# A change to a kernel

A Trainium2 kernel in raw Bass. Each change is traced through the code before it is run; then its result is given, and at the end why.

## The inputs

From the reference program:

~~~python
D_MODEL = 1024
BATCH = 1
SEQ = 256
DEPTH = 2
DEC_BATCH = 8
DEC_SEQ = 8
PAST_LEN = 256
PAGE_SIZE = 128
N_EVEN = (DEPTH + 1) // 2
N_ODD = DEPTH // 2
A_HEADS = 8
A_KV_HEADS = 2
A_HEAD_DIM = D_MODEL // 16
A_WIDTH = A_HEADS * A_HEAD_DIM
ROT_DIM = A_HEAD_DIM // 4
ROPE_THETA = 500000.0
IDX_HEADS = 4
IDX_DIM = A_HEAD_DIM
TOPK_MAX = 256
Q_BLOCK = 128
RET_HEADS = 4
RET_HEAD_DIM = D_MODEL // 8
RET_WIDTH = RET_HEADS * RET_HEAD_DIM
RET_THETA = 10000.0
RET_CHUNK = 128
D_RNN = D_MODEL
RG_BLOCKS = 8
RG_BLOCK_W = D_RNN // RG_BLOCKS
CONV_W = 4
RG_C = 8.0
D_FF = 128 * ((8 * D_MODEL // 3 + 127) // 128)
EPS = 1e-6
N_MOD = 9
EVEN_SIZES = (A_WIDTH, A_KV_HEADS * A_HEAD_DIM, A_KV_HEADS * A_HEAD_DIM, IDX_HEADS * IDX_DIM, IDX_HEADS, IDX_DIM,
              RET_WIDTH, RET_WIDTH, RET_WIDTH, RET_WIDTH)
P_EVEN = sum(EVEN_SIZES)
kernel_name = 'hybrid_dsa_retention_rglru_step'
~~~

The reference program's inputs, by name, type and shape:

~~~text
x_prompt: float32 [1, 256, 1024]
x_sample: float32 [8, 8, 1024]
cache_k: float32 [1, 20, 128, 2, 64]
cache_v: float32 [1, 20, 128, 2, 64]
cache_kidx: float32 [1, 20, 128, 64]
state_ret: float32 [1, 8, 4, 128, 128]
state_conv: float32 [1, 8, 3, 1024]
state_rglru: float32 [1, 8, 1024]
page_table: int32 [8, 2]
c_prompt: float32 [1, 1024]
c_sample: float32 [8, 1024]
w_ada: float32 [2, 1024, 9216]
b_ada: float32 [2, 9216]
g_pre: float32 [2, 3, 1024]
g_post: float32 [2, 3, 1024]
w_ffn_gate: float32 [2, 2, 1024, 2816]
w_ffn_up: float32 [2, 2, 1024, 2816]
w_ffn_down: float32 [2, 2, 2816, 1024]
w_in_even: float32 [1, 1024, 3140]
w_out_even: float32 [1, 1024, 1024]
w_in_odd: float32 [1, 1024, 2048]
w_out_odd: float32 [1, 1024, 1024]
conv_w: float32 [1, 4, 1024]
conv_b: float32 [1, 1024]
w_rg_a: float32 [1, 8, 128, 128]
b_rg_a: float32 [1, 1024]
w_rg_x: float32 [1, 8, 128, 128]
b_rg_x: float32 [1, 1024]
rg_lambda: float32 [1, 1024]
~~~

## The kernel

This version passes the check below. Parts that the changes do not touch are left out, as marked.

~~~python
from contextlib import ExitStack
import numpy as np
import concourse.bass as bass
from concourse import mybir
P = 128
F32 = mybir.dt.float32
F32R = mybir.dt.float32r
I32 = mybir.dt.int32
ALU = mybir.AluOpType
ACT = mybir.ActivationFunctionType
AX = mybir.AxisListType.X
D = 1024
KC = D // P
PTOK = 256
NB, NT = 8, 8
STOK = NB * NT
TOK = PTOK + STOK
NCOND = 1 + NB
FF = 2816
FC = FF // P
HFC = FC // 2
# ... lines 22 to 28 stand in the diff
PAGE = 128
N_PHYS = 20
HD = 64
NH, NKV = 8, 2
NR = NH // NKV
# ... lines 34 to 47 left out
B_V, B_WI = 8, 9
# ... lines 49 to 69 stand in the diff
        self.eng, self.sem, self.n = eng, sem, 0
    def did(self, ins):
        ins.then_inc(self.sem, 1)
        self.n += 1
        return self.n
    def wait(self, at=None):
        self.eng.wait_ge(self.sem, self.n if at is None else at)
# ... lines 77 to 84 left out
def row(ap3, i):
    if isinstance(i, int):
        return ap3[i]
    return ap3[bass.ds(i, 1), :, :].rearrange("o p n -> p (o n)")
def build(nc, t):
    with ExitStack() as ctx:
        sems = {}
        def sem(name):
            if name not in sems:
                sems[name] = ctx.enter_context(nc.semaphore(name))
            return sems[name]
        def sb(name, shape, dt=F32):
            return ctx.enter_context(nc.sbuf_tensor(name, shape, dt))
# ... lines 98 to 115 left out
        w_raw = sb("w_raw", [P, 2, 2048])
        w_hi = [sb(f"w_hi{s}", [P, 2048], F32R) for s in range(2)]
        w_lo = [sb(f"w_lo{s}", [P, 2048], F32R) for s in range(2)]
# ... lines 119 to 121 left out
        relu = rb("relu", [P, 2, 4 * P])
# ... lines 123 to 134 stand in the diff
        rstd = sb("rstd", [P, TOK])
        rms = sb("rms", [P, TOK])
        eps = sb("eps", [P, 1])
        sqacc = sb("sqacc", [P, TOK])
# ... lines 139 to 154 stand in the diff
        stack, pb = phase()
        mid_hi = pb("mid_hi", [P, FC, TOK], F32R)
        mid_lo = pb("mid_lo", [P, FC, TOK], F32R)
# ... lines 158 to 209 left out
        w_landed = [[sem(f"w_landed{s}{h}") for h in range(2)] for s in range(2)]
# ... lines 211 to 220 stand in the diff
        sil_ready = sem("sil_ready")
        gu_free = sem("gu_free")
        mid_high = sem("mid_high")
# ... lines 224 to 226 left out
        y_evac = sem("y_evac")
# ... lines 228 to 231 left out
        xmod_ready = sem("xmod_ready")
# ... lines 233 to 239 stand in the diff
        dve_step = sem("dve_step")
        act_step = sem("act_step")
        SUB = {"down0": 0, "even_out": 1, "down1": 2, "down2": 3, "odd_out": 4, "down3": 5}
        PREP = {"gate0": 0, "even_in": 1, "even_out": 2, "gate1": 3, "gate2": 4, "odd_in": 5,
                "odd_out": 6, "gate3": 7}
        PNORM = {"gate0": 0, "even_in": 1, "gate1": 2, "gate2": 3, "odd_in": 4, "gate3": 5}
        def scale_at(sub, k):
            return CH_L * (sub // 3) + (3 * (sub % 3) + 1) * KC + k
        def shift_at(sub, k):
            return CH_L * (sub // 3) + (3 * (sub % 3)) * KC + k
        def gate_at(sub, k):
# ... lines 251 to 266 stand in the diff
            return ap2.rearrange("p (b t) -> p b t", b=NB)
        p_evac = sem("p_evac")
        rope_mm = sem("rope_mm")
        rope_done = sem("rope_done")
        perm_in, rope_in = sem("perm_in"), sem("rope_in")
        even_in_dma = sem("even_in_dma")
        PB = 4
# ... lines 274 to 293 left out
        pt_done, pt_ready, pv_done, pv_out = sem("pt_done"), sem("pt_ready"), sem("pv_done"), sem("pv_out")
# ... lines 295 to 299 left out
        UNITS = [("p", qt, j) for qt in range(2) for j in range(NR)] + [("s", bh, 0) for bh in range(2)]
        N_PU = 2 * NR
        def unit_keys(u):
            kind, a, _ = UNITS[u]
# ... lines 304 to 307 left out
        def logit_banks(u):
            nk = unit_keys(u)
            if UNITS[u][0] == "p":
# ... lines 311 to 316 stand in the diff
            for dst, src in ((bias_p[:, :, :], t["bias_p"]), (bias_s[:, :], t["bias_s"]),
# ... lines 318 to 321 left out
                gp.dma_start(dst, src).then_inc(even_in_dma, 16)
            gp.dma_start(ones_h[:, :], t["ones_h"]).then_inc(perm_in, 16)
            gp.wait_ge(xn_ready, 8 * (PREP["even_in"] + 1))
# ... lines 325 to 349 left out
        def pe_even(pe, three_passes, w_half, both_blocks):
# ... lines 351 to 391 left out
            def after(b):
# ... lines 393 to 414 left out
                elif b == 19:
                    pe.wait_ge(weighed, 1)
                    for bh in range(2):
# ... lines 418 to 424 stand in the diff
                if b > 1:
# ... lines 426 to 866 left out
        xc_ready = sem("xc_ready")
        conv_ready = sem("conv_ready")
# ... lines 869 to 885 left out
            def tile(c):
                s, j = (base + c) % 2, c % 2
                pe.wait_ge(xc_ready, CR + c - 1)
                if c == 0:
                    both_blocks("odd_in", s, (0, 1), True).then_inc(w_used, 1)
                    return
                for h in range(2):
                    w_half(base + c, h)
                    for k in range(KC):
                        last = three_passes(ps[:, 2 * j + h, 0:TOK], s, (h * KC + k) * P, xn_hi[:, k, :],
                                            xn_lo[:, k, :], k == 0, k == KC - 1)
                    last.then_inc(half_used if h == 0 else w_used, 1)
# ... lines 898 to 1032 left out
        block = ctx.enter_context(nc.Block())
        @block.sync
        def _(sp_):
            def load_w(src, tile, n, width=2048):
                s = slot(n)
                for h, cols in enumerate(halves(width)):
# ... lines 1039 to 1109 stand in the diff
                        at_slot((W_BASE[stage] + j) % 2)
                        load_w(t["pj"], first_tile + 2 * i + j, W_BASE[stage] + 2 * i + j)
# ... lines 1112 to 1129 left out
        def _(pe):
            def three_passes(out, s, w_at, xhi, xlo, start, stop):
                hi = w_hi[s][:, w_at:w_at + P]
                pe.matmul(out, hi, xhi, start=start, stop=False)
                pe.matmul(out, hi, xlo, start=False, stop=False)
                return pe.matmul(out, w_lo[s][:, w_at:w_at + P], xhi, start=False, stop=stop)
            def w_half(n, h):
                pe.wait_ge(w_split, CR + 2 * n + h + 1)
            def both_blocks(stage, s, banks, signal_half=False):
                w_half(W_BASE[stage], 0)
                w_half(W_BASE[stage], 1)
                for k in range(KC):
                    pe.wait_ge(xn_ready, 8 * PREP[stage] + k + 1)
                    for b in range(2):
                        last = three_passes(ps[:, banks[b], 0:TOK], s, (b * KC + k) * P, xn_hi[:, k, :],
                                            xn_lo[:, k, :], k == 0, k == KC - 1)
# ... lines 1146 to 1175 stand in the diff
                    pe.wait_ge(sqx_ready, 8 * s + k + 1)
                    last = pe.matmul(ps[:, B_STAT, 0:TOK], ones_d[:, :], sqx[:, k, :],
                                     start=(k == 0), stop=(k == KC - 1))
                last.then_inc(stat_done, 1)
            def stat_y(stage):
                pe.wait_ge(y_evac, CR + 8 * (SUB[stage] + 1))
                pe.matmul(ps[:, B_STAT, 0:TOK], ones_d[:, :], sqacc[:, :], start=True, stop=True)\
                  .then_inc(stat_done, 1)
            def gate_up(ff):
                stage = f"gate{ff}"
# ... lines 1186 to 1193 stand in the diff
                        else:
                            for b in range(2):
                                w_half(n, b)
                                for k in range(KC):
# ... lines 1198 to 1230 stand in the diff
                        s = (W_BASE[stage] + j) % 2
                        if first and j == 0:
                            pe.wait_ge(y_evac, CR + 8 * SUB[stage])
                            both_blocks(stage, s, (0, 1), True).then_inc(w_used, 1)
                            continue
                        for b in range(2):
                            w_half(W_BASE[stage] + 2 * i + j, b)
                            q = 8 * SUB[stage] + 4 * i + 2 * j + b
                            pe.wait_ge(y_evac, CR + q - 1)
                            for k in range(KC):
                                last = three_passes(ps[:, b, 0:TOK], s, (b * KC + k) * P, xn_hi[:, k, :],
                                                    xn_lo[:, k, :], k == 0, k == KC - 1)
                            last.then_inc(half_used if b == 0 else w_used, 1)
# ... lines 1244 to 1258 stand in the diff
            down(0)
            stat_y("down0")
# ... lines 1261 to 1281 left out
        def _(act):
            def split_w(n, s, width=2048):
                act.wait_ge(w_used, CR + n - 1)
                for h, cols in enumerate(halves(width)):
                    act.wait_ge(w_landed[s][h], 16 * (half_of(n) + 1))
                    act.activation(w_hi[s][:, cols], w_raw[:, s, cols], ACT.Copy).then_inc(w_high, 1)
# ... lines 1288 to 1307 stand in the diff
                act.wait_ge(stat_done, s)
                act.activation(rms[:, :], ps[:, B_STAT, 0:TOK], ACT.Sqrt, bias=eps[:, 0:1]).then_inc(rms_ready, 1)
# ... lines 1310 to 1315 left out
            def modulate(prep):
                sub = PNORM[prep]
                act.wait_ge(coef_ready, 2 * sub + 1)
                for k in range(KC):
                    act.wait_ge(xr_ready, 8 * sub + k + 1)
                    steps.did(act.activation(f[:, k, 0:PTOK], f[:, k, 0:PTOK], ACT.Identity,
                                             scale=modT[:, scale_at(sub, k), 0:1],
                                             bias=modT[:, shift_at(sub, k), 0:1]))
                    steps.wait()
                    act.wait_ge(xmod_ready, 8 * sub + k + 1)
                    act.activation(xn_hi[:, k, :], f[:, k, :], ACT.Copy).then_inc(xn_high, 1)
            def gate_up(ff):
                stage = f"gate{ff}"
                def body(i, first=False):
                    for j in range(2):
                        n, p = W_BASE[stage] + 2 * i + j, FC * ff + 2 * i + j
# ... lines 1332 to 1348 stand in the diff
                               scale=gate_of(stage, m)[:, 0:1])
                act.activation(sq2[:, b, :], ps[:, b, 0:TOK], ACT.Square).then_inc(sq_ready, 1)
            def gate_of(stage, m):
                return at(modT, gate_at(SUB[stage], 0) + m)
# ... lines 1353 to 1359 stand in the diff
                            if not (last and ff == N_FFN - 1 and j == 3):
# ... lines 1361 to 1370 stand in the diff
            def out_projection(stage, done):
                act.wait_ge(coef_ready, 2 * SUB[stage] + 2)
                with act.Fori(0, 2) as i:
                    for j in range(2):
# ... lines 1375 to 1377 left out
                        leave(stage, 8 * SUB[stage] + 4 * i + 2 * j, 0, 4 * i + 2 * j)
# ... lines 1379 to 1403 stand in the diff
            gate_up(0)
# ... lines 1405 to 1408 left out
            root(3)
# ... lines 1410 to 1416 stand in the diff
            root(5)
# ... lines 1418 to 1444 left out
        def _(dve):
            def split_w(n, s, width=2048):
                for h, cols in enumerate(halves(width)):
# ... lines 1448 to 1483 stand in the diff
                dve.wait_ge(rms_ready, s)
                dve.reciprocal(rstd[:, :], rms[:, :]).then_inc(rstd_ready, 1)
                dve.wait_ge(rstd_ready, s)
            def add_residual(stage):
                def add(k):
                    steps.wait(marks[k])
                    dve.tensor_tensor(x[:, k, :], x[:, k, :], f[:, k, :], ALU.add).then_inc(x_ready, 1)
# ... lines 1491 to 1515 left out
            def gate_up(ff):
                stage = f"gate{ff}"
                def body(i, first=False):
                    for j in range(2):
# ... lines 1520 to 1527 stand in the diff
                           .then_inc(gu_free, 1)
# ... lines 1529 to 1539 stand in the diff
                                  per_sample(at(modT, gate_at(SUB[stage], 0) + m)[:, 1:NCOND]), ALU.mult)
                dve.wait_ge(y_evac, CR + q)
                dve.tensor_tensor(sqacc[:, :], sqacc[:, :], sq2[:, b, :], ALU.add).then_inc(y_evac, 1)
            def start_sum():
                steps.did(dve.memset(sqacc[:, :], 0.0))
                steps.wait()
            def down(ff):
# ... lines 1547 to 1565 stand in the diff
                start_sum()
                with dve.Fori(0, 2) as i:
                    for j in range(2):
# ... lines 1569 to 1571 left out
                        dve.wait_ge(w_used, CR + W_BASE[stage] + 2 * i + j + 1)
                        leave(stage, 8 * SUB[stage] + 4 * i + 2 * j + 1, 1, 4 * i + 2 * j + 1)
            def softplus_start():
                z, w = sp[0], sp[2]
                dve.wait_ge(lam_in, 16)
                steps.did(dve.tensor_scalar(w[:, :], lam[:, :], -1.0, None, ALU.mult))
                steps.wait()
                dve.tensor_tensor(z[:, :], w[:, :], lam[:, :], ALU.max).then_inc(sp_e, 1)
            def softplus():
# ... lines 1581 to 1592 left out
                for odd in range(17, 1, -2):
                    steps.did(dve.scalar_tensor_tensor(acc[:, :], acc[:, :], 1.0 / odd, s2_[:, :],
                                                       ALU.add, ALU.mult))
                    steps.wait()
                steps.did(dve.scalar_tensor_tensor(acc[:, :], acc[:, :], 1.0, u[:, :], ALU.add, ALU.mult))
                steps.did(dve.tensor_scalar(w[:, :], w[:, :], 0.0, None, ALU.max))
                steps.wait()
                steps.did(dve.scalar_tensor_tensor(acc[:, :], acc[:, :], 2.0, w[:, :], ALU.mult, ALU.add))
                steps.wait()
# ... lines 1602 to 1627 stand in the diff
            scale_factors(1)
# ... lines 1629 to 1634 left out
            out_projection("even_out", EVEN_IN_TILES)
# ... lines 1636 to 1642 stand in the diff
            gate_up(1)
# ... lines 1644 to 1669 left out
            invert(12)
# ... lines 1671 to 1687 stand in the diff
    inv_a = np.power(np.float32(500000.0), -np.arange(0, 16, 2, dtype=np.float32) / np.float32(16))
    inv_r = np.power(np.float32(10000.0), -np.linspace(0.0, 1.0, 64, dtype=np.float32))
    for kind, starts, half, inv in ((0, (0, HD), 8, inv_a), (1, (0,), 64, inv_r)):
# ... lines 1691 to 1704 left out
    ds = np.maximum(tok[None, :] - tok[:, None], 0)
# ... lines 1706 to 1729 left out
def lay_out(a):
# ... lines 1731 to 1734 left out
    d["b_ada"] = a["b_ada"].reshape(2 * CH_L, P).T
# ... lines 1736 to 1743 stand in the diff
    d["down"] = wd.transpose(0, 4, 1, 3, 2, 5).reshape(N_FFN * 2 * KC, P, HFC * P)
    at_ = np.cumsum([0, 512, 128, 128, 256, 4, 64, 512, 512, 512])
    q0, k0, v0, qi0, wi0, ki0, rq0, rk0, rv0, rg0 = at_
    r = lambda s, n: list(range(s, s + n))
    cols = []
# ... lines 1749 to 1762 left out
    cols = sum([r(P * c, P) + r(D + P * c, P) for c in range(KC)], [])
# ... lines 1764 to 1807 left out
~~~

## The check

Each version is built for the chip and then run in the instruction-level simulator with its race detector on. The run must end, and the outputs must be finite and agree with the reference within bounds. A version can fail by a data race, a semaphore race, a deadlock, NaN or inf, wrong values, a read of memory that it has not written, or a refusal by the build. The simulator fills memory that was never written with NaN and refuses most reads of bytes that still belong to an earlier tile.

## Change 1, to the kernel above

~~~diff
--- before.py
+++ after.py
@@ -22,7 +22,8 @@
 N_FFN = 4
 NMOD = 9
 ADA_COLS = 256
-GROUPS = NMOD * D // ADA_COLS
+A_SLOTS = 6
+A_UNITS = 2 * NMOD
 CH_L = NMOD * KC
 EPS = 1e-6
 PAST = 256
@@ -49,21 +50,33 @@
 B_RQK = 10
 B_RV, B_RG = 18, 22
 EVEN_BLOCKS = 26
-A_FRONT = 8
 EVEN_IN_TILES = EVEN_BLOCKS // 2
 OUT_TILES = KC // 2
 ODD_IN_TILES = KC
 W_BASE = {}
 _n = 0
-for _stage, _count in (("front", A_FRONT), ("gate0", FC), ("down0", 2 * KC), ("even_in", EVEN_IN_TILES),
+for _stage, _count in (("gate0", FC), ("down0", 2 * KC), ("even_in", EVEN_IN_TILES),
                        ("even_out", OUT_TILES), ("gate1", FC), ("down1", 2 * KC),
                        ("gate2", FC), ("down2", 2 * KC), ("odd_in", ODD_IN_TILES),
                        ("odd_out", OUT_TILES), ("gate3", FC), ("down3", 2 * KC)):
     W_BASE[_stage] = _n
     _n += _count
 W_TILES = _n
-A_BASE = {"gate0": 8, "down0": 30, "gate1": 38, "down1": 60, "down2": 68}
-A_GROUPS = 2 * GROUPS
+ADA_PLAN = [("front", 0, 2 * KC)]
+ADA_PLAN += [("gate0", c, 2 - c % 2) for c in range(FC - 1)]
+ADA_PLAN += [("down0", m, 2) for m in range(KC)]
+ADA_PLAN += [("gate1", c, 2 - c % 2) for c in range(FC - 1)]
+ADA_PLAN += [("down1", m, 2) for m in range(KC)]
+ADA_PLAN += [("gate2", c, 1) for c in range(FC - 2)]
+ADA_PLAN += [("down2", m, 2 if m < 6 else 0) for m in range(KC)]
+ADA_PIECES = {}
+_n = 0
+for _stage, _at, _count in ADA_PLAN:
+    ADA_PIECES[_stage, _at] = range(_n, _n + _count)
+    _n += _count
+assert _n == KC * A_UNITS, _n
+def units_at(stage, i):
+    return [p // KC for p in ADA_PIECES.get((stage, i), ()) if p % KC == KC - 1]
 CR = 2
 class Steps:
     def __init__(self, eng, sem):
@@ -123,12 +136,10 @@
         score_p = rb("score_p", [P, 3 * P])
         bias_r = rb("bias_r", [P, 2, KEYS_S])
         under.close()
-        a_raw = sb("a_raw", [P, 2, 1024])
-        a_hi = [sb(f"a_hi{s}", [P, 1024], F32R) for s in range(2)]
-        a_lo = [sb(f"a_lo{s}", [P, 1024], F32R) for s in range(2)]
+        a_raw = sb("a_raw", [P, A_SLOTS, 4 * ADA_COLS])
         modT = sb("modT", [P, 2 * CH_L, NCOND])
-        ada_row = sb("ada_row", [32 + 2 * NCOND, ADA_COLS])
-        c2 = sb("c2", [P, KC, 2 * NCOND], F32R)
+        ada_row = sb("ada_row", [P, ADA_COLS])
+        c32 = sb("c32", [P, KC, 32])
         b_ada = sb("b_ada", [P, 2 * CH_L])
         g_pre = sb("g_pre", [P, 6, KC])
         g_post = sb("g_post", [P, 6, KC])
@@ -139,16 +150,15 @@
         sq2 = sb("sq2", [P, 2, TOK])
         ident = sb("ident", [P, P])
         ones_d = sb("ones_d", [P, P])
-        sel2 = sb("sel2", [32 + 2 * NCOND, 2 * NCOND])
+        sel4 = sb("sel4", [P, 4 * NCOND])
         spl8 = sb("spl8", [P, KC])
         spl8n = sb("spl8n", [P, KC])
         pages = sb("pages", [1, 2 * NB], I32)
         cT = sb("cT", [P, KC, NCOND])
-        cS = sb("cS", [P, KC, NCOND])
         lam = sb("lam", [P, KC])
         sp = [sb(f"sp{i}", [P, KC]) for i in range(5)]
         ps = ctx.enter_context(nc.psum_tensor("ps", [P, 8, 512], F32))
-        B_ADA, B_MOD, B_STAT = (4, 7), 5, 6
+        B_ADA, B_MOD, B_STAT = 4, 5, 6
         def phase():
             stack = ExitStack()
             return stack, lambda name, shape, dt=F32: stack.enter_context(nc.sbuf_tensor(name, shape, dt))
@@ -211,10 +221,11 @@
         w_high = sem("w_high")
         w_split = sem("w_split")
         w_used = sem("w_used")
-        a_landed = [sem(f"a_landed{s}") for s in range(2)]
-        a_high, a_split, a_used = sem("a_high"), sem("a_split"), sem("a_used")
+        a_first = [sem(f"a_first{s}") for s in range(A_SLOTS)]
+        a_landed = [sem(f"a_landed{s}") for s in range(A_SLOTS)]
+        a_used = sem("a_used")
         row_ready = sem("row_ready")
-        row_zero = sem("row_zero")
+        c_zero = sem("c_zero")
         sel_done = sem("sel_done")
         mod_ready = sem("mod_ready")
         coef_ready = sem("coef_ready")
@@ -233,7 +244,7 @@
         xn_high = sem("xn_high")
         xn_ready = sem("xn_ready")
         const_in, sel_in, bada_in = sem("const_in"), sem("sel_in"), sem("bada_in")
-        c_in, c_silu, c_high, c_split = sem("c_in"), sem("c_silu"), sem("c_high"), sem("c_split")
+        c_in, c_silu = sem("c_in"), sem("c_silu")
         sp_e, sp_done = sem("sp_e"), sem("sp_done")
         lam_in = sem("lam_in")
         out_done = sem("out_done")
@@ -251,16 +262,22 @@
             return CH_L * (sub // 3) + (3 * (sub % 3) + 2) * KC + k
         def halves(width):
             return slice(0, 1024), slice(1024, width)
-        DOWN_LOOPS = {0: ((0, 4, True),), 1: ((0, 4, True),), 2: ((0, 2, True), (2, 4, False)), 3: ((0, 4, False),)}
         def down_loops(eng, ff, body):
-            if ff == 2:
-                body(0, True)
-                body(1, True)
-                body(2, False)
+            if ff < N_FFN - 1:
+                for i in range(KC // 2 - 1):
+                    body(i)
             else:
                 with eng.Fori(0, KC // 2 - 1) as i:
-                    body(i, ff < 2)
-            body(KC // 2 - 1, ff < 2, True)
+                    body(i)
+            body(KC // 2 - 1, True)
+        def gate_loops(eng, ff, body):
+            body(0, True)
+            if ff < N_FFN - 1:
+                for i in range(1, HFC):
+                    body(i)
+            else:
+                with eng.Fori(1, HFC) as i:
+                    body(i)
         def per_sample(ap2):
             return ap2.unsqueeze(2).to_broadcast([P, NB, NT])
         def tokens(ap2):
@@ -311,6 +328,12 @@
                 return ps[:, 4 + u % 2, 0:NKV * nk].rearrange("p (g n) -> p g n", g=NKV)
             first = 4 if u == N_PU else 0
             return ps[:, first:first + 2, 0:nk]
+        def ada_loads(gp, stages):
+            for stage, i, _ in ADA_PLAN:
+                if stage in stages:
+                    for p in ADA_PIECES[stage, i]:
+                        gp.wait_ge(a_used, p - A_SLOTS + 1)
+                        gp.dma_start(a_raw[:, p % A_SLOTS, :], row(t["ada"], p)).then_inc(a_landed[p % A_SLOTS], 16)
         def gp_even(gp):
             gp.wait_ge(w_used, CR + W_BASE["even_in"])
             gp.dma_start(perm[:, :, :], t["perm"]).then_inc(perm_in, 16)
@@ -418,7 +441,7 @@
                         last = pe.matmul(ps[0:STOK, 6, 0:KEYS_S], sel_s[:, bh, :], relu[:, 1 - bh, 0:KEYS_S],
                                          start=(bh == 0), stop=(bh == 1))
                     last.then_inc(ixs_done, 1)
-            pe.wait_ge(mod_ready, 1 + (A_BASE["down0"] + KC) // 2)
+            pe.wait_ge(mod_ready, units_at("down0", KC - 1)[-1] + 1)
             pe.wait_ge(perm_in, 32)
             both_blocks("even_in", base % 2, (0, 1), True).then_inc(w_used, 1)
             for b in range(1, EVEN_BLOCKS):
@@ -1039,71 +1062,44 @@
                     if not (isinstance(n, int) and n < 2):
                         sp_.wait_ge(w_split, CR + 2 * n + h - 3)
                     sp_.dma_start(w_raw[:, s, cols], row(src, tile)[:, cols]).then_inc(w_landed[s][h], 16)
-            def load_a(g):
-                for h in range(2):
-                    if not (isinstance(g, int) and g == A_FRONT):
-                        sp_.wait_ge(a_split, CR + 2 * (g - A_FRONT) + h - 1)
-                    sp_.dma_start(a_raw[:, h, :], row(t["ada"], 2 * g + h)).then_inc(a_landed[h], 16)
+            def load_a(p):
+                sp_.wait_ge(a_used, p - A_SLOTS + 1) if p >= A_SLOTS else None
+                sp_.dma_start(a_raw[:, p % A_SLOTS, :], row(t["ada"], p)).then_inc(a_first[p % A_SLOTS], 16)
             def slot(n):
                 return n % 2 if isinstance(n, int) else n_slot[0]
             n_slot = [0]
             def at_slot(s):
                 n_slot[0] = s
-            def load_front(n):
-                s = slot(n)
-                for h, cols in enumerate(halves(2048)):
-                    if not (isinstance(n, int) and n < 2):
-                        sp_.wait_ge(w_split, CR + 2 * n + h - 3)
-                    sp_.dma_start(w_raw[:, s, cols], row(t["ada"], 2 * n + h)).then_inc(w_landed[s][h], 16)
             sp_.dma_start(cT[:, :, :], t["cT"].rearrange("k p c -> p k c")).then_inc(c_in, 16)
-            load_front(0)
-            load_front(1)
+            for p in range(A_SLOTS):
+                load_a(p)
+            sp_.dma_start(sel4[:, :], t["sel4"]).then_inc(sel_in, 16)
+            sp_.dma_start(b_ada[:, :], t["b_ada"]).then_inc(bada_in, 16)
             sp_.dma_start(lam[:, :], t["lam"]).then_inc(lam_in, 16)
-            sp_.dma_start(sel2[:, :], t["sel2"]).then_inc(sel_in, 16)
-            sp_.dma_start(b_ada[:, :], t["b_ada"]).then_inc(bada_in, 16)
             for dst, src in ((g_pre[:, :, :], t["g_pre"]),
                              (g_post[:, :, :], t["g_post"]), (ident[:, :], t["ident"]),
                              (ones_d[:, :], t["ones_d"]),
                              (pages[:, :], t["pages"])):
                 sp_.dma_start(dst, src).then_inc(const_in, 16)
-            with sp_.Fori(1, A_FRONT // 2) as q:
-                for j in range(2):
-                    at_slot(j)
-                    load_front(2 * q + j)
+            for p in range(A_SLOTS, KC):
+                load_a(p)
             sp_.dma_start(x[:, :, :], t["x"].rearrange("k p n -> p k n")).then_inc(const_in, 16)
-            load_a(A_FRONT)
+            for p in range(KC, 2 * KC):
+                load_a(p)
             def gate_loads(ff):
                 stage = f"gate{ff}"
-                for first, lo, hi in ((True, 0, 1), (False, 1, HFC)):
-                    def body(i):
-                        for j in range(2):
-                            at_slot((W_BASE[stage] + j) % 2)
-                            load_w(t["gu"], FC * ff + 2 * i + j, W_BASE[stage] + 2 * i + j)
-                            if stage in A_BASE and not (ff == 0 and first and j == 0):
-                                load_a(A_BASE[stage] + 2 * i + j)
-                    if first:
-                        body(0)
-                    else:
-                        with sp_.Fori(lo, hi) as i:
-                            body(i)
+                def body(i, first=False):
+                    for j in range(2):
+                        at_slot((W_BASE[stage] + j) % 2)
+                        load_w(t["gu"], FC * ff + 2 * i + j, W_BASE[stage] + 2 * i + j)
+                gate_loops(sp_, ff, body)
             def down_loads(ff):
                 stage = f"down{ff}"
-                for lo, hi, ada in DOWN_LOOPS[ff]:
-                    def body(i, first=False):
-                        for m in range(2):
-                            for h in range(2):
-                                j = 2 * m + h
-                                at_slot((W_BASE[stage] + j) % 2)
-                                load_w(t["down"], 2 * KC * ff + 4 * i + j, W_BASE[stage] + 4 * i + j, HFC * P)
-                            if ada and not (first and m == 0):
-                                load_a(A_BASE[stage] + 2 * i + m)
-                    if lo == 0 and stage == "down2":
-                        body(0, True)
-                        lo = 1
-                    with sp_.Fori(lo, hi) as i:
-                        body(i)
-                if stage == "down1":
-                    load_a(A_BASE["down2"])
+                def body(i, last=False):
+                    for j in range(4):
+                        at_slot((W_BASE[stage] + j) % 2)
+                        load_w(t["down"], 2 * KC * ff + 4 * i + j, W_BASE[stage] + 4 * i + j, HFC * P)
+                down_loops(sp_, ff, body)
             def proj_loads(stage, first_tile, count):
                 with sp_.Fori(0, count // 2) as i:
                     for j in range(2):
@@ -1146,30 +1142,30 @@
                         if k == KC - 1 and b == 0 and signal_half:
                             last.then_inc(half_used, 1)
                 return last
-            def ada_product(g, j, front=False):
-                pe.wait_ge(row_ready, CR + g - 1)
-                for h in range(2):
-                    if front:
-                        w_half(g, h)
+            def ada_pieces(stage, i):
+                for p in ADA_PIECES.get((stage, i), ()):
+                    u, k = divmod(p, KC)
+                    if k == 0 and u >= 2:
+                        pe.wait_ge(row_ready, u - 1)
+                    if p < 2 * KC:
+                        pe.wait_ge(a_first[p % A_SLOTS], 16 * (p // A_SLOTS + 1))
                     else:
-                        pe.wait_ge(a_split, CR + 2 * (g - A_FRONT) + h + 1)
-                    for k in range(KC // 2):
-                        at_ = ((KC // 2 * h if front else 0) + k) * ADA_COLS
-                        for part, w in enumerate((w_hi[j], w_lo[j]) if front else (a_hi[h], a_lo[h])):
-                            last = pe.matmul(ps[0:2 * NCOND, B_ADA[j], 0:ADA_COLS], c2[:, KC // 2 * h + k, :],
-                                             w[:, at_:at_ + ADA_COLS], start=(h == k == part == 0),
-                                             stop=(h == part == 1 and k == KC // 2 - 1))
-                    if not front:
-                        last.then_inc(a_used, 1)
-                if front:
-                    last.then_inc(w_used, 1)
-            def ada_transpose(q):
-                pe.wait_ge(row_ready, CR + 2 * q + 2)
-                pe.wait_ge(mod_ready, 1 + q)
-                for c in range(2):
-                    last = pe.matmul(ps[:, B_MOD, 2 * c * NCOND:2 * (c + 1) * NCOND],
-                                     ada_row[:, c * P:(c + 1) * P], sel2[:, :], start=True, stop=True)
-                last.then_inc(sel_done, 1)
+                        pe.wait_ge(a_landed[p % A_SLOTS], 16 * ((p - 2 * KC) // A_SLOTS + 1))
+                    half = ADA_COLS * (u % 2)
+                    for g in range(4):
+                        last = pe.matmul(ps[32 * g:32 * (g + 1), B_ADA, half:half + ADA_COLS], c32[:, k, :],
+                                         a_raw[:, p % A_SLOTS, ADA_COLS * g:ADA_COLS * (g + 1)],
+                                         start=(k == 0), stop=(k == KC - 1))
+                    last.then_inc(a_used, 1)
+            def ada_transpose(stage, i):
+                for u in units_at(stage, i):
+                    pe.wait_ge(row_ready, u + 1)
+                    if u:
+                        pe.wait_ge(mod_ready, u)
+                    for c in range(2):
+                        last = pe.matmul(ps[:, B_MOD, 4 * c * NCOND:4 * (c + 1) * NCOND],
+                                         ada_row[:, c * P:(c + 1) * P], sel4[:, :], start=True, stop=True)
+                    last.then_inc(sel_done, 1)
             def stat_x(prep):
                 s = PNORM[prep]
                 for k in range(KC):
@@ -1186,8 +1182,8 @@
                 def body(i, first=False):
                     for j in range(2):
                         n, p, s = W_BASE[stage] + 2 * i + j, FC * ff + 2 * i + j, (W_BASE[stage] + j) % 2
-                        if stage in A_BASE:
-                            ada_product(A_BASE[stage] + 2 * i + j, j)
+                        if ff < N_FFN - 1:
+                            ada_pieces(stage, 2 * i + j)
                         pe.wait_ge(gu_free, CR + p - 1)
                         if first and j == 0:
                             both_blocks(stage, s, (0, 1)).then_inc(w_used, 1)
@@ -1198,33 +1194,31 @@
                                     last = three_passes(ps[:, 2 * j + b, 0:TOK], s, (b * KC + k) * P,
                                                         xn_hi[:, k, :], xn_lo[:, k, :], k == 0, k == KC - 1)
                             last.then_inc(w_used, 1)
-                    if stage in A_BASE:
-                        ada_transpose(A_BASE[stage] // 2 + i)
-                body(0, True)
-                with pe.Fori(1, HFC) as i:
-                    body(i)
+                        if ff < N_FFN - 1:
+                            ada_transpose(stage, 2 * i + j)
+                gate_loops(pe, ff, body)
             def down(ff):
                 stage = f"down{ff}"
                 pe.wait_ge(mid_ready, FC * (ff + 1))
-                for lo, hi, ada in DOWN_LOOPS[ff]:
-                    with pe.Fori(lo, hi) as i:
-                        for m in range(2):
-                            q = 8 * SUB[stage] + 2 * i + m
-                            if ada:
-                                ada_product(A_BASE[stage] + 2 * i + m, m)
-                            pe.wait_ge(y_evac, CR + q - 1)
-                            for h in range(2):
-                                j = 2 * m + h
-                                s, n = (W_BASE[stage] + j) % 2, W_BASE[stage] + 4 * i + j
-                                for k in range(HFC):
-                                    if k in (0, KC):
-                                        w_half(n, k // KC)
-                                    c = HFC * h + k
-                                    last = three_passes(ps[:, m, 0:TOK], s, k * P, mid_hi[:, c, :],
-                                                        mid_lo[:, c, :], c == 0, c == FC - 1)
-                                last.then_inc(w_used, 1)
-                        if ada:
-                            ada_transpose(A_BASE[stage] // 2 + i)
+                def body(i, end=False):
+                    for m in range(2):
+                        q = 8 * SUB[stage] + 2 * i + m
+                        if ff < N_FFN - 1:
+                            ada_pieces(stage, 2 * i + m)
+                        pe.wait_ge(y_evac, CR + q - 1)
+                        for h in range(2):
+                            j = 2 * m + h
+                            s, n = (W_BASE[stage] + j) % 2, W_BASE[stage] + 4 * i + j
+                            for k in range(HFC):
+                                if k in (0, KC):
+                                    w_half(n, k // KC)
+                                c = HFC * h + k
+                                last = three_passes(ps[:, m, 0:TOK], s, k * P, mid_hi[:, c, :],
+                                                    mid_lo[:, c, :], c == 0, c == FC - 1)
+                            last.then_inc(w_used, 1)
+                        if ff < N_FFN - 1:
+                            ada_transpose(stage, 2 * i + m)
+                down_loops(pe, ff, body)
             def out_projection(stage):
                 def body(i, first=False):
                     for j in range(2):
@@ -1244,15 +1238,11 @@
                 body(0, True)
                 with pe.Fori(1, 2) as i:
                     body(i)
-            for s_, v in ((w_used, CR), (a_used, CR), (sel_done, 1)):
-                pe.sem_inc(s_, v)
-            pe.wait_ge(c_split, 1)
+            pe.sem_inc(w_used, CR)
+            pe.wait_ge(c_silu, 1)
             pe.wait_ge(sel_in, 16)
-            pe.wait_ge(row_zero, 1)
-            with pe.Fori(0, A_FRONT // 2) as q:
-                for j in range(2):
-                    ada_product(2 * q + j, j, True)
-                ada_transpose(q)
+            ada_pieces("front", 0)
+            ada_transpose("front", 0)
             pe.wait_ge(const_in, 16 * 6)
             stat_x("gate0")
             gate_up(0)
@@ -1288,20 +1278,13 @@
             def half_of(n):
                 return n // 2 if isinstance(n, int) else n_half[0]
             n_half = [0]
-            def split_a(g):
-                for h in range(2):
-                    act.wait_ge(a_landed[h], 16 * (g - A_FRONT + 1))
-                    act.wait_ge(a_used, CR + 2 * (g - A_FRONT) + h - 1)
-                    act.activation(a_hi[h][:, :], a_raw[:, h, :], ACT.Copy).then_inc(a_high, 1)
-            def ada_copy(q, j, front=False):
-                if front:
-                    act.wait_ge(w_used, CR + 2 * q + j + 1)
-                else:
-                    act.wait_ge(a_used, CR + 4 * q + 2 * (j - A_FRONT) + 2)
-                if j == 0:
-                    act.wait_ge(sel_done, 1 + q)
-                act.activation(ada_row[32 * j:32 * j + 2 * NCOND, :], ps[0:2 * NCOND, B_ADA[j], 0:ADA_COLS],
-                               ACT.Copy).then_inc(row_ready, 1)
+            def ada_copy(stage, i):
+                for u in units_at(stage, i):
+                    act.wait_ge(a_used, KC * (u + 1))
+                    if u:
+                        act.wait_ge(sel_done, u)
+                    half = ADA_COLS * (u % 2)
+                    act.activation(ada_row[:, :], ps[:, B_ADA, half:half + ADA_COLS], ACT.Copy).then_inc(row_ready, 1)
             def ahead(stage):
                 split_w(W_BASE[stage] + 1, (W_BASE[stage] + 1) % 2)
             def root(s):
@@ -1332,17 +1315,14 @@
                         if not (first and j == 0):
                             n_half[0] = (W_BASE[stage] + j + 1) // 2 + i
                             split_w(n + 1, (W_BASE[stage] + j + 1) % 2)
-                        if stage in A_BASE:
-                            ada_copy(A_BASE[stage] // 2 + i, j)
-                            split_a(A_BASE[stage] + 2 * i + j + 1)
+                        if ff < N_FFN - 1:
+                            ada_copy(stage, 2 * i + j)
                         act.wait_ge(w_used, CR + n + 1)
                         act.wait_ge(gu_free, CR + p - 1)
                         act.activation(sil[:, j, :], ps[:, 2 * j, 0:TOK], ACT.Silu).then_inc(sil_ready, 1)
                         act.wait_ge(gu_free, CR + p + 1)
                         act.activation(at(mid_hi, 2 * i + j), hbuf[:, j, :], ACT.Copy).then_inc(mid_high, 1)
-                body(0, True)
-                with act.Fori(1, HFC) as i:
-                    body(i)
+                gate_loops(act, ff, body)
             def leave(stage, q, b, m):
                 act.wait_ge(y_evac, CR + q - 1)
                 act.activation(at(f, m)[:, 0:PTOK], ps[:, b, 0:PTOK], ACT.Copy,
@@ -1353,7 +1333,7 @@
             def down(ff):
                 stage = f"down{ff}"
                 act.wait_ge(coef_ready, 2 * SUB[stage] + 2)
-                def body(i, ada, last=False):
+                def body(i, last=False):
                     for m in range(2):
                         for h in range(2):
                             j = 2 * m + h
@@ -1361,10 +1341,8 @@
                                 n_half[0] = (W_BASE[stage] + j + 1) // 2 + 2 * i
                                 split_w(W_BASE[stage] + 4 * i + j + 1, (W_BASE[stage] + j + 1) % 2,
                                         2048 if last and j == 3 else HFC * P)
-                        if ada:
-                            ada_copy(A_BASE[stage] // 2 + i, m)
-                            if not (last and ff == 0 and m == 1 or stage == "down2" and i == 1 and m == 1):
-                                split_a(A_BASE[stage] + 2 * i + m + 1)
+                        if ff < N_FFN - 1:
+                            ada_copy(stage, 2 * i + m)
                         act.wait_ge(w_used, CR + W_BASE[stage] + 4 * i + 2 * m + 2)
                         leave(stage, 8 * SUB[stage] + 2 * i + m, m, 2 * i + m)
                 down_loops(act, ff, body)
@@ -1379,25 +1357,18 @@
                         act.wait_ge(w_used, CR + W_BASE[stage] + 2 * i + j + 1)
                         leave(stage, 8 * SUB[stage] + 4 * i + 2 * j + 1, 1, 4 * i + 2 * j + 1)
             steps = Steps(act, act_step)
-            for s_, v in ((mid_high, CR), (row_ready, CR), (p_evac, PB), (xc_ready, CR)):
+            for s_, v in ((mid_high, CR), (p_evac, PB), (xc_ready, CR)):
                 act.sem_inc(s_, v)
             act.wait_ge(c_in, 16)
-            steps.did(act.activation(cS[:, :, :], cT[:, :, :], ACT.Silu))
-            steps.wait()
-            act.activation(c2[:, :, 0:NCOND], cS[:, :, :], ACT.Copy).then_inc(c_high, 1)
+            act.wait_ge(c_zero, 1)
+            act.activation(c32[:, :, 0:NCOND], cT[:, :, :], ACT.Silu).then_inc(c_silu, 1)
             n_half[0] = 0
-            split_w(0, 0)
-            act.wait_ge(row_zero, 1)
-            with act.Fori(0, A_FRONT // 2) as q:
-                for j in range(2):
-                    n_half[0] = q + j
-                    split_w(2 * q + j + 1, 1 - j)
-                    ada_copy(q, j, True)
             act.wait_ge(sp_e, 1)
             steps.did(act.activation(sp[1][:, :], sp[0][:, :], ACT.Exp, scale=-1.0))
             act.wait_ge(const_in, 16 * 6)
             squares_x("gate0")
-            split_a(A_FRONT)
+            split_w(0, 0)
+            ada_copy("front", 0)
             ahead("gate0")
             root(1)
             modulate("gate0")
@@ -1410,7 +1381,6 @@
             modulate("even_in")
             act_even(act, steps, split_w, n_half)
             out_projection("even_out", EVEN_IN_TILES)
-            split_a(A_BASE["gate1"])
             ahead("gate1")
             root(4)
             squares_x("gate1")
@@ -1448,36 +1418,29 @@
                     dve.wait_ge(w_high, 2 * n + h + 1)
                     dve.tensor_tensor(w_lo[s][:, cols], w_raw[:, s, cols], w_hi[s][:, cols].bitcast(F32),
                                       ALU.subtract).then_inc(w_split, 1)
-            def split_a(g):
-                for h in range(2):
-                    dve.wait_ge(a_high, 2 * (g - A_FRONT) + h + 1)
-                    dve.tensor_tensor(a_lo[h][:, :], a_raw[:, h, :], a_hi[h][:, :].bitcast(F32), ALU.subtract)\
-                       .then_inc(a_split, 1)
-            def ada_bias(q):
-                dve.wait_ge(sel_done, 1 + q + 1)
-                if isinstance(q, int):
-                    dst, bias = modT[:, 4 * q:4 * q + 4, :], b_ada[:, 4 * q:4 * q + 4]
-                else:
-                    dst, bias = modT[:, bass.ds(4 * q, 4), :], b_ada[:, bass.ds(4 * q, 4)]
-                dve.tensor_tensor(dst.rearrange("p (g c) n -> p c g n", g=2),
-                                  ps[:, B_MOD, 0:4 * NCOND].rearrange("p (c g n) -> p c g n", c=2, g=2),
-                                  bias.rearrange("p (g c) -> p c g", g=2).unsqueeze(3)
-                                  .to_broadcast([P, 2, 2, NCOND]), ALU.add).then_inc(mod_ready, 1)
+            def ada_bias(stage, i):
+                for u in units_at(stage, i):
+                    dve.wait_ge(sel_done, u + 1)
+                    dst, bias = modT[:, KC * u:KC * (u + 1), :], b_ada[:, KC * u:KC * (u + 1)]
+                    dve.tensor_tensor(dst.rearrange("p (g c) n -> p c g n", g=4),
+                                      ps[:, B_MOD, 0:8 * NCOND].rearrange("p (c g n) -> p c g n", c=2, g=4),
+                                      bias.rearrange("p (g c) -> p c g", g=4).unsqueeze(3)
+                                      .to_broadcast([P, 2, 4, NCOND]), ALU.add).then_inc(mod_ready, 1)
             def scale_factors(sub):
-                dve.wait_ge(mod_ready, 1 + MOD_GROUPS(sub, 1) // 2)
+                dve.wait_ge(mod_ready, mod_units(sub, 1))
                 m = modT[:, scale_at(sub, 0):scale_at(sub, KC), :]
                 dve.scalar_tensor_tensor(m, m, 1.0, g_pre[:, sub, :].unsqueeze(2).to_broadcast([P, KC, NCOND]),
                                          ALU.add, ALU.mult).then_inc(coef_ready, 1)
                 dve.wait_ge(coef_ready, 2 * sub + 1)
             def gate_factors(sub):
-                dve.wait_ge(mod_ready, 1 + MOD_GROUPS(sub, 2) // 2)
+                dve.wait_ge(mod_ready, mod_units(sub, 2))
                 m = modT[:, gate_at(sub, 0):gate_at(sub, KC), :]
                 dve.scalar_tensor_tensor(m, m, 1.0 if sub % 3 == 1 else 0.5,
                                          g_post[:, sub, :].unsqueeze(2).to_broadcast([P, KC, NCOND]),
                                          ALU.mult, ALU.mult).then_inc(coef_ready, 1)
                 dve.wait_ge(coef_ready, 2 * sub + 2)
-            def MOD_GROUPS(sub, which):
-                return GROUPS * (sub // 3) + 4 * (3 * (sub % 3) + which + 1)
+            def mod_units(sub, which):
+                return NMOD * (sub // 3) + 3 * (sub % 3) + which + 1
             def ahead(stage):
                 split_w(W_BASE[stage] + 1, (W_BASE[stage] + 1) % 2)
             def invert(s):
@@ -1520,8 +1483,6 @@
                         n, p = W_BASE[stage] + 2 * i + j, FC * ff + 2 * i + j
                         if not (first and j == 0):
                             split_w(n + 1, (W_BASE[stage] + j + 1) % 2)
-                        if stage in A_BASE:
-                            split_a(A_BASE[stage] + 2 * i + j + 1)
                         dve.wait_ge(sil_ready, p + 1)
                         dve.wait_ge(mid_high, CR + p - 1)
                         dve.tensor_tensor(hbuf[:, j, :], ps[:, 2 * j + 1, 0:TOK], sil[:, j, :], ALU.mult)\
@@ -1529,11 +1490,9 @@
                         dve.wait_ge(mid_high, CR + p + 1)
                         dve.tensor_tensor(at(mid_lo, 2 * i + j), hbuf[:, j, :],
                                           at(mid_hi, 2 * i + j).bitcast(F32), ALU.subtract).then_inc(mid_ready, 1)
-                    if stage in A_BASE:
-                        ada_bias(A_BASE[stage] // 2 + i)
-                body(0, True)
-                with dve.Fori(1, HFC) as i:
-                    body(i)
+                        if ff < N_FFN - 1:
+                            ada_bias(stage, 2 * i + j)
+                gate_loops(dve, ff, body)
             def leave(stage, q, b, m):
                 dve.wait_ge(sq_ready, q + 1)
                 dve.tensor_tensor(tokens(at(f, m)[:, PTOK:TOK]), tokens(ps[:, b, PTOK:TOK]),
@@ -1547,19 +1506,17 @@
                 stage = f"down{ff}"
                 gate_factors(SUB[stage])
                 start_sum()
-                def body(i, ada, last=False):
+                def body(i, last=False):
                     for m in range(2):
                         for h in range(2):
                             j = 2 * m + h
                             if not (last and ff == N_FFN - 1 and j == 3):
                                 split_w(W_BASE[stage] + 4 * i + j + 1, (W_BASE[stage] + j + 1) % 2,
                                         2048 if last and j == 3 else HFC * P)
-                        if ada and not (last and ff == 0 and m == 1 or stage == "down2" and i == 1 and m == 1):
-                            split_a(A_BASE[stage] + 2 * i + m + 1)
                         dve.wait_ge(w_used, CR + W_BASE[stage] + 4 * i + 2 * m + 2)
                         leave(stage, 8 * SUB[stage] + 2 * i + m, m, 2 * i + m)
-                    if ada:
-                        ada_bias(A_BASE[stage] // 2 + i)
+                        if ff < N_FFN - 1:
+                            ada_bias(stage, 2 * i + m)
                 down_loops(dve, ff, body)
             def out_projection(stage, done):
                 gate_factors(SUB[stage])
@@ -1602,26 +1559,18 @@
                 steps.did(dve.tensor_scalar(spl8[:, :], acc[:, :], -8.0, None, ALU.mult))
                 dve.tensor_scalar(spl8n[:, :], acc[:, :], 8.0, None, ALU.mult).then_inc(sp_done, 1)
             steps = Steps(dve, dve_step)
-            for s_, v in ((w_split, CR), (a_split, CR), (gu_free, CR), (y_evac, CR), (mod_ready, 1),
-                          (rope_done, CR), (conv_ready, CR)):
+            for s_, v in ((w_split, CR), (gu_free, CR), (y_evac, CR), (rope_done, CR), (conv_ready, CR)):
                 dve.sem_inc(s_, v)
-            dve.wait_ge(c_high, 1)
-            dve.tensor_tensor(c2[:, :, NCOND:2 * NCOND], cS[:, :, :], c2[:, :, 0:NCOND].bitcast(F32),
-                              ALU.subtract).then_inc(c_split, 1)
+            dve.memset(c32[:, :, :], 0.0).then_inc(c_zero, 1)
             dve.memset(eps[:, :], EPS)
-            dve.memset(ada_row[:, :], 0.0).then_inc(row_zero, 1)
+            softplus_start()
             split_w(0, 0)
-            softplus_start()
             dve.wait_ge(bada_in, 16)
-            with dve.Fori(0, A_FRONT // 2) as q:
-                for j in range(2):
-                    split_w(2 * q + j + 1, 1 - j)
-                ada_bias(q)
+            ada_bias("front", 0)
             dve.wait_ge(const_in, 16 * 6)
             scale_factors(0)
             ahead("gate0")
             invert(1)
-            split_a(A_FRONT)
             normed("gate0")
             gate_up(0)
             down(0)
@@ -1636,7 +1585,6 @@
             scale_factors(2)
             ahead("gate1")
             invert(4)
-            split_a(A_BASE["gate1"])
             add_residual("even_out")
             invert(5)
             normed("gate1")
@@ -1671,17 +1619,19 @@
             add_residual("down3")
         @block.gpsimd
         def _(gp):
+            ada_loads(gp, ("gate0", "down0"))
             gp.wait_ge(const_in, 16 * 6)
             gp_even(gp)
+            gp.wait_ge(pv_done, len(UNITS))
+            ada_loads(gp, ("gate1", "down1", "gate2", "down2"))
             gp_odd(gp)
 def tables():
     pos = np.concatenate([np.arange(PTOK), np.tile(PAST + np.arange(NT), NB)]).astype(np.float32)
     step = np.concatenate([np.arange(PTOK) % P, np.tile(np.arange(NT), NB)]).astype(np.float32)
     own = np.repeat(np.arange(NB), NT)
     tok = np.tile(np.arange(NT), NB)
-    two = np.tile(np.eye(NCOND), (2, 1))
     out = {"ident": np.eye(P), "ones_d": np.full((P, P), 1.0 / D), "ones_h": np.full((P, P), 1.0 / P),
-           "sel2": np.block([[two, 0 * two], [np.zeros((32 - 2 * NCOND, 2 * NCOND))], [0 * two, two]])}
+           "sel4": np.kron(np.eye(4), np.eye(32, NCOND))}
     perm = np.zeros((P, 2, P))
     rope = np.zeros((P, 4, TOK))
     rope[:, 0] = 1.0
@@ -1736,8 +1686,8 @@
     d["g_pre"] = a["g_pre"].reshape(6, KC, P).transpose(2, 0, 1)
     d["g_post"] = a["g_post"].reshape(6, KC, P).transpose(2, 0, 1)
     d["pages"] = a["page_table"].reshape(1, 2 * NB).astype(np.int32)
-    w = a["w_ada"].reshape(2, 2, KC // 2, P, GROUPS, ADA_COLS)
-    d["ada"] = w.transpose(0, 4, 1, 3, 2, 5).reshape(2 * GROUPS * 2, P, KC // 2 * ADA_COLS)
+    w = a["w_ada"].reshape(2, KC, P, NMOD, 4 * ADA_COLS)
+    d["ada"] = w.transpose(0, 3, 1, 2, 4).reshape(KC * A_UNITS, P, 4 * ADA_COLS)
     gu = np.stack([a["w_ffn_gate"].reshape(N_FFN, KC, P, FC, P), a["w_ffn_up"].reshape(N_FFN, KC, P, FC, P)])
     d["gu"] = gu.transpose(1, 4, 3, 0, 2, 5).reshape(N_FFN * FC, P, 2 * KC * P)
     wd = a["w_ffn_down"].reshape(N_FFN, 2, HFC, P, KC, P)
~~~

### Trace

1. Hunks in order.
   - Constants: `A_SLOTS = 6`, `A_UNITS = 18`. The front weight tiles go, and `ADA_PLAN`, `ADA_PIECES` and `units_at` arrive.
   - Buffers: `a_raw` has six 4 KiB slots, `a_hi`/`a_lo` go, and `ada_row` has 128 rows. `c32` and `sel4` are new, and `B_ADA` becomes the single bank 4 instead of banks 4 and 7.
   - Semaphores: `a_first` and `a_landed` per slot, and `c_zero`. `row_zero`, `c_high` and `c_split` go.
   - Loops: gate and down loops are unrolled except for the last feed-forward.
   - Queues: SP loads pieces 0 to 15 and GpSimd loads the rest. PE gets `ada_pieces`/`ada_transpose`, ACT `ada_copy`, DVE `ada_bias`/`mod_units`.
   - Host layout: `sel4` and `d["ada"]`.

2. Piece counts. Front is 16. gate0 has 11 even chunks of 2 and 10 odd of 1, so 32. down0 is 16, gate1 32, down1 16, gate2 20, down2 12. The total is 144 = 8 · 18, so the assert holds. Units by stage: front 0–1, gate0 2–5, down0 6–7, gate1 8–11, down1 12–13, gate2 14–15 plus part of 16, down2 the rest of 16 and 17.

3. Are units ready when wanted? `mod_units(0,1)` = 2 (front). `gate_factors(0)` wants 3 (gate0). `mod_units(2,1)` = 8 (down0), and `mod_units(4,1)` = 14 (down1). The last, `mod_units(5,2)` = 18, falls in down2. Each precedes its consumer.

4. Slots. Piece 6 on SP waits `a_used >= 1`, so piece 0 has left slot 0. Piece 16 on GpSimd waits 11, so piece 10 has left slot 4. PE waits `a_first` up to 16·(15//6+1) = 48, and piece 22 waits `a_landed[4] >= 32`. A slot is reloaded only after PE has waited for its preceding load, so completion increments of two loads never mix on one semaphore. This closes.

5. Values. `d["ada"]` row 8u+k holds contraction chunk k of unit u. Group g writes partitions 32g to 32g+31. `sel4` is kron(I4, eye(32,9)), [128, 36], and picks rows 32g+r into column 9g+r. Chunk 2g+c is what the `"p (g c) n -> p c g n"` rearrange with g=4 stores. Rows 9 to 31 of each group come from the zeros in `c32`: DVE memset, then `c_zero`, ACT writes 0:9, then `c_silu`, on which PE waits. No unwritten byte enters.

6. Operand legality. Both matmul operands are F32, with 32 stationary columns and 256 output columns inside one bank. Output partitions start at 0, 32, 64 and 96, the column tile positions the Trainium skill (TensorE: Matmul & The Clock Gate) allows. `ada_copy` reads PSUM on ACT, which is allowed.

7. Does `eps` lose its order with the removed `row_zero`? `dve.memset(eps...)` precedes `softplus_start`, whose final op increments `sp_e`. ACT waits `sp_e` before any `root`. DVE is strict FIFO, and `softplus_start` also makes semaphore waits on its own steps, so ACT's wait covers the write.

8. Does the start hang? SP issues pieces 0 to 5, the tables, 6 and 7, `x`, then 8 to 15, then gate tile 0. PE needs `c_silu`, `sel_in` and the pieces, nothing from ACT's copy before piece 15, because `if k == 0 and u >= 2` skips units 0 and 1. ACT reaches `split_w(0, 0)`, for which `w_used` starts at 2, then `ada_copy`. DVE emits `sp_e` before its split. Then u=0: copy, transpose, bias; u=1: the copy waits `sel_done >= 1` and the transpose waits `mod_ready >= 1`. No cycle.

9. Space: `a_raw` 24 KiB equals the former 8 + 16 KiB. `c32` 1024 bytes replaces 576 + 288, and `sel4` adds 72. Growth is about 232 bytes.

10. Weight bookkeeping: every `W_BASE` falls by 8, an even number, so slot parity stays. Tiles 0 and 1 skip the reuse wait, and tile 2 waits `w_split` 3 and 4. `n // 2` landing counts still start at 0. This holds.

11. Bank 4: can ACT read it while PE writes? Unit u uses `half = ADA_COLS * (u % 2)`, so units 0 and 1 lie in columns 0:256 and 256:512 of the same 2 KiB bank. ACT's copy of unit 0 waits `a_used >= 8` and reads all 128 partitions. PE runs straight on with pieces 8 to 15 into the other half, with no row wait. ACT's other gates are `const_in`, whose `x` load precedes load 8 on SP, and `w_landed[0]`, whose loads are issued after load 15, itself gated by `a_used >= 10`. So ACT may start once about ten pieces are used, while PE still owes up to five. Nothing makes ACT wait for `a_used >= 16`.

12. Is that only a start-up matter? In gate0, chunk c=10 gets pieces 31 and 32. Piece 31 ends unit 3 (half 1). Piece 32 starts unit 4 (half 0) in the same `ada_pieces` call and waits only `row_ready >= 3`, the copy of unit 2. ACT's copy of unit 3 needs `a_used >= 32`, met when piece 31 ends. `ada_transpose`, which would hold PE for `row_ready >= 4`, comes after piece 32. So PE writes bank 4 while ACT may read it, in all four quadrants. At c=4, by contrast, pieces 22 and 23 end unit 2, and the transpose's row wait orders piece 24. Gate1 repeats gate0's straddle at its c=10.

13. Does disjointness of columns close it? The Trainium skill (PSUM) states that a TensorE write and a ScalarE read in the same bank and quadrant collide whether or not they touch the same bytes, and that the reader gets wrong data. The former code kept consecutive products in banks 4 and 7. The halves protect bytes, and the bits do no harm, since a finished unit never accumulates again; the halves do not separate the bank.

14. Bank 5: PE's transpose of u waits `mod_ready >= u`, DVE's read of the preceding unit. Ordered. Before even_in, PE waits `mod_ready >= 8`, so banks 4 and 5 are quiet for the logits.

15. Weighing: layout, counts, slots and waits close. The open fault is bank 4, first in the front (pieces 11 to 15 against the copy of unit 0), again at piece 32. The overlap is unordered and likely in time, since four fp32 matmuls per piece leave PE long behind the loads. The remaining doubt is whether the detector works by bank or by byte. The forecast is a data race reported as a PSUM bank conflict.

Verdict before the run: it fails with a data race (chance of passing: 36 in 100).

### Result

The version failed with a data race.

~~~text
PsumBankConflict: PSUM bank conflict (core 0): Activation READ(ps) and the earlier PE WRITE(ps) both use PSUM bank 4, partitions 0-31, and nothing orders them: the earlier instruction is PE instruction #61 and engine Activation is only synchronized with PE instructions through #40.
Prior Instruction I-984 :  PE Matmult wait:S[a_first3]>=48 out=[dt.float32@ps_set+2304:[[4096, 32], [1, 256]]] in=[dt.float32@a_raw_set+3072:[[6144, 128], [1, 256]], dt.float32@c32_set+224:[[256, 128], [1, 32]]] start_tensor_calc=False stop_tensor_calc=True tile_size=(128, 32) tile_position=(0, 0) 
Current Instruction I-9535 : ACT Activation wait:S[a_used]>=8 out=[dt.float32@ada_row_set:[[256, 128], [1, 256]]] in=[dt.float32@ps_set+2048:[[4096, 128], [1, 256]], 0, 1, 0] func=ActivationFunctionType.Copy  update:S[row_ready]++1
~~~

## Trying a fix

Steps 11 to 13 found this fault. The message shows it in the front: the Activation copy, released by `a_used` >= 8, is synchronized with PE only through #40, while PE #61, behind `a_first3` >= 48, writes `ps` bank 4 for unit 1. Steps 12's straddles at piece 32 and in gate1 share it. Alternate units need separate banks; waiting for the preceding copy would stop the front before load 15.

~~~diff
--- before.py
+++ after.py
@@ -159,5 +159,5 @@
         sp = [sb(f"sp{i}", [P, KC]) for i in range(5)]
         ps = ctx.enter_context(nc.psum_tensor("ps", [P, 8, 512], F32))
-        B_ADA, B_MOD, B_STAT = 4, 5, 6
+        B_ADA, B_MOD, B_STAT = (4, 7), 5, 6
         def phase():
             stack = ExitStack()
@@ -1152,7 +1152,6 @@
                     else:
                         pe.wait_ge(a_landed[p % A_SLOTS], 16 * ((p - 2 * KC) // A_SLOTS + 1))
-                    half = ADA_COLS * (u % 2)
                     for g in range(4):
-                        last = pe.matmul(ps[32 * g:32 * (g + 1), B_ADA, half:half + ADA_COLS], c32[:, k, :],
+                        last = pe.matmul(ps[32 * g:32 * (g + 1), B_ADA[u % 2], 0:ADA_COLS], c32[:, k, :],
                                          a_raw[:, p % A_SLOTS, ADA_COLS * g:ADA_COLS * (g + 1)],
                                          start=(k == 0), stop=(k == KC - 1))
@@ -1284,6 +1283,5 @@
                     if u:
                         act.wait_ge(sel_done, u)
-                    half = ADA_COLS * (u % 2)
-                    act.activation(ada_row[:, :], ps[:, B_ADA, half:half + ADA_COLS], ACT.Copy).then_inc(row_ready, 1)
+                    act.activation(ada_row[:, :], ps[:, B_ADA[u % 2], 0:ADA_COLS], ACT.Copy).then_inc(row_ready, 1)
             def ahead(stage):
                 split_w(W_BASE[stage] + 1, (W_BASE[stage] + 1) % 2)
~~~

Unit u + 1 now lies in the other bank, and unit u + 2 returns only after PE's wait for `row_ready` >= u + 1, the copy of unit u. This covers the front and both straddles. Bank 7 served the former products in the same stages, and the last transposes before even_in and odd_in order its readers. Counts and space stay. A second fault in the new queues or left-out lines remains possible, but the printed waits close. Chance of passing: 82 in 100.

The patched version passed the check.

The run confirms that the check passes with adjacent units in banks 4 and 7; it was not run on a chip. The patch cures the fault and adds no wait. It gives up only the single-bank placement: bank 7 is in use again. The cause's "Alternate units need separate banks" is false as worded: here the adjacent units do whose copy and matmuls nothing orders, while u and u + 2 share a bank behind the row wait. "Bank 7 served the former products in the same stages" is false too: the former code made its products in the front, gate0, down0, gate1, down1 and the first four blocks of down2, while the new plan also has pieces in gate2 and in two more blocks of down2. The other uses of bank 7 stand partly in left-out lines, so for them the text rests on the passed check. The straddles were mended by the same lines, which no run tested alone.

## Why change 1 failed

The deciding rule is the Trainium skill's (PSUM): two engines on one bank and quadrant collide even at disjoint columns. The checker enforced it by bank. Before change 1, `B_ADA[j]` put consecutive products in banks 4 and 7, so PE wrote one while ACT copied the other.

A chip would be harmed wherever the accesses overlap in time: by that page, error 1004 and wrong data for the reader. Not run there.

The trace in hindsight. The forecast was right; steps 11 and 13 decided it.

Step 11 is false in "PE still owes up to five", as is step 15 in "pieces 11 to 15". Load 15 waits `a_used >= 15 - 6 + 1` = 10, so pieces 0 to 9 are done and six, 10 to 15, may remain.

The result settles step 15's doubt: for two engines in PSUM the detector works by bank and quadrant, not by byte.

Step 12's second conflict, piece 32 against the copy of unit 3, was not reported by the run. Its lines hold, and the patched version lacks it: unit 3 is in bank 7, unit 4 in bank 4.

To carry over. When a change puts successive PSUM products into halves of one bank, check that each copy-out by another engine is ordered against the next product's matmuls. Disjoint columns of a bank and quadrant do not separate two engines.
